# A change to a kernel

A Trainium2 kernel in raw Bass. Each change is traced through the code before it is run; then its result is given, and at the end why.

## The inputs

From the reference program:

~~~python
D_MODEL = 1024
BATCH = 1
SEQ = 512
DEPTH = 2
N_META = 16
ROPE_THETA = 500000.0
EPS = 1e-6
Q_BLOCK = 128
CHUNK = 128
NEG = -1e30
MLA_HEADS = 8
MLA_NOPE = 64
MLA_ROPE = 32
MLA_QK = MLA_NOPE + MLA_ROPE
MLA_V = 64
MLA_Q_RANK = 384
MLA_KV_RANK = 256
SSD_HEADS = 8
SSD_HEAD_DIM = 64
SSD_INNER = SSD_HEADS * SSD_HEAD_DIM
SSD_GROUPS = 2
SSD_STATE = 64
SSD_CONV = 5
SSD_CONV_CH = SSD_INNER + 2 * SSD_GROUPS * SSD_STATE
DIFF_HEADS = 4
DIFF_QK = 64
DIFF_V = 2 * DIFF_QK
DIFF_ROPE = DIFF_QK // 4
MLSTM_HEADS = 4
MLSTM_QK = 64
MLSTM_V = 128
D_MIX = MLA_HEADS * MLA_V + SSD_INNER + DIFF_HEADS * DIFF_V + MLSTM_HEADS * MLSTM_V
D_FF = -(-8 * D_MODEL // (3 * 256)) * 256
IN_COLS = sum(IN_SPLITS)
kernel_name = 'hybrid_mla_ssd_diff_mlstm_encoder'
~~~

The reference program's inputs, by name, type and shape:

~~~text
x: float32 [1, 512, 1024]
meta_tokens: float32 [16, 1024]
attn_norm_g: float32 [2, 1024]
w_in: float32 [2, 1024, 5056]
mla_q_norm_g: float32 [2, 384]
mla_kv_norm_g: float32 [2, 256]
mla_w_uq: float32 [2, 384, 768]
mla_w_ukv: float32 [2, 256, 1024]
mla_q_head_g: float32 [2, 96]
mla_k_head_g: float32 [2, 96]
mla_out_g: float32 [2, 512]
ssd_conv_w: float32 [2, 5, 768]
ssd_conv_b: float32 [2, 768]
ssd_dt_bias: float32 [2, 2, 8]
ssd_a_log: float32 [2, 2, 8]
ssd_d: float32 [2, 8]
ssd_norm_g: float32 [2, 512]
diff_q_head_g: float32 [2, 64]
diff_k_head_g: float32 [2, 64]
diff_lambda: float32 [2, 4, 64]
diff_out_g: float32 [2, 128]
mlstm_i_bias: float32 [2, 2, 4]
mlstm_f_bias: float32 [2, 2, 4]
mlstm_out_g: float32 [2, 128]
w_out: float32 [2, 2048, 1024]
ffn_norm_g: float32 [2, 1024]
w_ffn_in: float32 [2, 1024, 5632]
w_ffn_out: float32 [2, 2816, 1024]
~~~

## The kernel

This version passes the check below. Parts that the changes do not touch are left out, as marked.

~~~python
from contextlib import ExitStack
import numpy as np
import concourse.bass as bass
from concourse import mybir
FP32 = mybir.dt.float32
FP32R = mybir.dt.float32r
BF16 = mybir.dt.bfloat16
ALU = mybir.AluOpType
ACT = mybir.ActivationFunctionType
AX = mybir.AxisListType
DEPTH, D_MODEL, N_META, SEQ = 2, 1024, 16, 512
EPS, NEG = 1e-6, -1e30
P = 128
T = N_META + SEQ
# ... lines 15 to 31 left out
G_TWO, G_SSD, G_ML = 7, 15, 27
# ... lines 33 to 44 left out
N_GROUP = G_FOUT + KD
# ... lines 46 to 59 left out
    at, out = 0, {}
# ... lines 61 to 117 left out
        self.sem, self.per = sem, per
    def at(self, layer, k):
        return layer * self.per + k
def trunk(nc, x_t, w_stream, w_heads, params, consts, out):
    ctx = ExitStack()
    with ctx:
# ... lines 124 to 131 left out
        proj = sb("proj", [P, N_IN * T])
# ... lines 133 to 151 left out
        kh = sb("kh", [P, 2, T])
        rows = qh[:, 0, 0:T]
        rows2 = kh[0:64, 1, :]
# ... lines 155 to 162 left out
        par = sb("par", [P, DEPTH, N_PARAM])
        sums = sb("sums", [P, 4])
        negmax = sb("negmax", [P, 2])
        rowmax = sb("rowmax", [P, 2])
        rsum = sb("rsum", [P, 2])
        ea = sb("ea", [P, 1])
        lam_p = sb("lam_p", [P, 2, DIFF_QK])
        lam_s = sb("lam_s", [P, 2])
        lam_e = sb("lam_e", [P, 2])
        neg_lam = sb("neg_lam", [P, 1])
        gain_d = sb("gain_d", [P, 1])
        eps = sb("eps", [P, 1])
        den = sb("den", [P, NT])
        den2 = sb("den2", [P, NT])
        hs = sb("hs", [P, 4 * NT])
        pb = ctx.enter_context(nc.psum_tensor("pb", [P, 8, 512], FP32))
        def C(name, rows_=slice(0, P)):
            return con[rows_, CONST[name][0]:CONST[name][1]]
        def par_at(layer, name, i=0, n=1, rows_=slice(0, P)):
            a = PARAM[name][0] + i
            return par[rows_, layer, a:a + n]
        def tile_of(buf, k, a=0, b=T, rows_=slice(0, P)):
            return buf[rows_, k * T + a:k * T + b]
        def halves(ap):
# ... lines 187 to 192 stand in the diff
            p = bank_pair(g)
            return pb[:, 2 * p, 0:SEQ] if kept(layer, g) else pair(p)
        def of_group(layer, g, ap):
            cut = kept(layer, g)
            return ap[:, cut] if cut else halves(ap)
        def token_major(buf, tile0):
            return buf[:, tile0 * T:tile0 * T + NT * 512].rearrange("p (i f) -> p i f", f=512)
        x_tok = v_tok[:, 0:NT * 512].rearrange("p (i f) -> p i f", f=512)
        v_ml = v_tok[:, :].rearrange("p (i h v) -> p i h v", h=ML_H, v=ML_V + 1)
        o_ml = o_tok
        k_tok = mbuf[:, :, :].rearrange("p a b -> p (a b)").rearrange("p (i c) -> p i c", c=ML_H * ML_QK)
        b_tok = qh[:, 1, :].rearrange("p (i n) -> p i n", n=SSD_G * SSD_N)
        s_ssd = o_tok[:, 0:N_STATE, :]
        s_ml = proj[:, MV * T:MV * T + N_STATE * 4 * (ML_V + 1)].rearrange("p (k d c) -> p k d c", d=2, c=2 * (ML_V + 1))
        mask_at = CONST["mask"][0]
        efg = con[:, mask_at + P:mask_at + P + 3 * NT * NDEC].rearrange("p (a i r) -> p a i r", i=NT, r=NDEC)
        edges = tile_of(proj, EDGES, 0, 2 * N_STATE * NDEC).rearrange("p (d i r) -> p d i r", d=2, r=NDEC)
        perm_c = tile_of(proj, PERMS, 0, P)
        perm_2 = tile_of(proj, PERMS, P, 2 * P)
        perm_v = tile_of(proj, TURNS, 0, 4 * P).rearrange("p (j m) -> p j m", m=P)
        moving = proj_r[:, XS * T:(XS + 4) * T].rearrange("p (j t) -> p j t", t=T)
        def e_set(n):
            a, w = E_SETS[n % 2] * T, 4 * TILES[TILE_ORDER[n]][1]
            return proj[:, a:a + 4 * w].rearrange("p (b t) -> p b t", t=w)
# ... lines 217 to 229 left out
        MIXED = [ZT + f for f in range(4)] + [MO + f for f in range(4)] + [CQ + f for f in range(4)] + [DV + f for f in range(4)]
# ... lines 231 to 239 left out
        def k_head(hd):
            return (kh[:, 0, :], kh[:, 1, :], tile_of(proj, CM))[hd % 3]
# ... lines 242 to 286 left out
            return (None, (0, 2), (2, 4), (4, 6), (6, 8))[i]
        def value_part(i):
            return ((0, 2), (2, 4), (4, 6), (6, 7), (7, 8))[i]
        def out_part(layer, i):
            if layer == DEPTH - 1:
                return (None, (0, 3), (3, 6), (6, 8))[i]
            return (None, (0, 2), (2, 4), (4, 6), (6, 8))[i]
        OPENING = (("p", 0, 0), ("p", 1, 0), ("t", 0, 0), ("t", 1, 0), ("p", 2, 0), ("t", 2, 0), ("p", 3, 0), ("t", 3, 0), ("t", 4, 0),
                   ("p", 4, 0), ("v", 0, 0), ("v", 1, 0), ("p", 0, 1), ("p", 1, 1), ("v", 2, 0), ("v", 3, 0), ("p", 2, 1), ("v", 4, 0),
                   ("p", 3, 1), ("p", 4, 1))
        def opening(value, turned_out, prep):
            for what, k, hd in OPENING:
                if what == "p":
                    prep(k, hd)
                elif what == "t":
                    turned_out(k)
                else:
                    value(k)
        def prepare(prep, layer, n):
            hd, i = n // n_q(layer), n % n_q(layer)
            if hd + 2 < MLA_H:
                stages = ((), (3,), (4,), (0, 1), (2,)) if layer < DEPTH - 1 else ((3,), (4,), (0, 1), (2,))
                for stage in stages[i]:
                    prep(stage, hd + 2)
# ... lines 311 to 317 stand in the diff
                return 0
            if G_ML <= g < G_OUT2:
                return 3
            return 1 + g % 3
        def turn_bank(idx):
            return idx % 2 if idx < TR_OM else TURN + idx % 2
        def raw_slot(layer, s):
            return (layer * N_RAW + s + (s >= N_IN)) % RAW
        def slot_end(g):
            return g + 1 if g < G_FOUT else S_FOUT + 3 * (g - G_FOUT + 1)
        const_in = signal("const_in", 0)
        table_in = signal("table_in", 0)
        eps_ready = signal("eps_ready", 0)
        par_in = signal("par_in", 0)
        x_in = [signal(f"x_in{k}", 0) for k in range(KD)]
        cleared = signal("cleared", 0)
        loaded = [signal(f"loaded{s}", 0) for s in range(RAW)]
        head_in = [signal(f"head_in{s}", 1) for s in range(4)]
        lead_ready = signal("lead_ready", N_SLOT)
        split = signal("split", N_SLOT)
        mixed_lead = signal("mixed_lead", KM - 1)
        mixed = signal("mixed", KM)
        w_used = signal("w_used", N_SLOT)
        evac = signal("evac", N_GROUP)
# ... lines 342 to 351 left out
        conv_act = signal("conv_act", 6)
# ... lines 353 to 445 left out
        def _(sp):
# ... lines 447 to 454 left out
            def released(r):
                l, s = r // N_RAW, r % N_RAW
                return (v_ps.sem, v_ps.at(l, NT)) if s == N_IN else (split.sem, split.at(l, s + 1 if s < N_IN else s))
            def streamed(n):
                l, s = n // N_RAW, n % N_RAW
                return l * N_RAW + TILE_AT[s] if s < N_IN else n
            for n in range(DEPTH * N_RAW):
                l, s = n // N_RAW, n % N_RAW
                if n < RAW:
                    continue
                sp.wait_ge(*released(n - RAW))
                sp.dma_start(raw[:, n % RAW, :], w_stream[streamed(n), :, :]).then_inc(loaded[n % RAW].sem, 16)
                if s == N_IN:
                    sp.wait_ge(w_used.sem, w_used.at(l, N_IN))
                    for c in range(4):
                        sp.dma_start(w_head[:, c, :], w_heads[4 * l + c, :, :]).then_inc(head_in[c].sem, 16)
            for k in range(KD):
                sp.wait_ge(evac.sem, evac.at(DEPTH - 1, G_FOUT + k + 1))
                sp.dma_start(out[:, k, :], h[:, k, N_META:T]).then_inc(stored.sem, 16)
            sp.wait_ge(stored.sem, 16 * KD)
        @block.gpsimd
        def _(pool):
            nc.gpsimd.memset(v_tok[:, :], 0.0).then_inc(cleared.sem, 1)
            nc.gpsimd.memset(mbuf[:, :, :], 0.0).then_inc(cleared.sem, 1)
# ... lines 479 to 484 stand in the diff
                pool.wait_ge(lead_ready.sem, n + 1)
                nc.gpsimd.tensor_tensor(parts[:, n % PARTS, 1, :], w, parts[:, n % PARTS, 0, :].bitcast(FP32),
                                        ALU.subtract).then_inc(split.sem, 1)
            chained = [0]
            def link(ins):
                chained[0] += 1
                ins.then_inc(pool_chain.sem, 1)
                pool.wait_ge(pool_chain.sem, chained[0])
            def rotate(l, e):
                hd, side = PREPS[e]
                buf, half = k_head(hd) if side else qh[:, hd % 2, 0:T], MLA_ROPE // 2
                first, second, both = slice(64, 64 + half), slice(96, 96 + half), slice(MLA_NOPE, MLA_ROWS)
                pool.wait_ge(rs_used.sem, rs_used.at(l, 11 + e + 1))
                link(nc.gpsimd.tensor_tensor(rstd[second, :], buf[first, :], C("sin_m", first), ALU.mult))
                link(nc.gpsimd.tensor_tensor(rstd[first, :], buf[second, :], C("sin_m", second), ALU.mult))
                link(nc.gpsimd.tensor_tensor(buf[both, :], buf[both, :], C("cos_m", both), ALU.mult))
                nc.gpsimd.tensor_tensor(buf[both, :], buf[both, :], rstd[both, :], ALU.add).then_inc(roped.sem, 1)
                pool.wait_ge(roped.sem, roped.at(l, 8 + e + 1))
            def mixed_split(l, k):
                cut = slice(N_META if k >= KD and l == DEPTH - 1 else 0, T)
                lead, other = (ap[:, cut] for ap in mixed_parts(k))
                src = mixed_source(k)[:, cut]
                nc.gpsimd.tensor_scalar(lead, src, 1.0, None, ALU.mult).then_inc(mixed_lead.sem, 1)
                pool.wait_ge(mixed_lead.sem, mixed_lead.at(l, k + 1))
                nc.gpsimd.tensor_tensor(other, src, lead.bitcast(FP32), ALU.subtract).then_inc(mixed.sem, 1)
# ... lines 510 to 550 left out
            def ssd_skip(l, n):
                i = TILE_ORDER[n]
                pool.wait_ge(off_ready.sem, off_ready.at(l, n))
                nc.gpsimd.tensor_tensor(kh[:, 1, 0:512].rearrange("p (h v) -> p h v", v=SSD_P),
# ... lines 555 to 557 left out
            def ssd_carried(l, n):
# ... lines 559 to 561 left out
                if 0 < i < NT - 1:
                    link(nc.gpsimd.tensor_tensor(t, t, kh[:, 0, 0:512], ALU.add))
                nc.gpsimd.tensor_tensor(t, t, kh[:, 1, 0:512], ALU.add).then_inc(off_ready.sem, 1)
# ... lines 565 to 596 left out
            def ml_sum(l, n):
# ... lines 598 to 600 left out
                nc.gpsimd.tensor_tensor(o, o, kh[:, 1, 0:4 * (ML_V + 1)].rearrange("p (h v) -> p h v", v=ML_V + 1)[:, :, 0:ML_V],
# ... lines 602 to 614 left out
            for l in range(DEPTH):
                for s in range(G_SSD + 1):
# ... lines 617 to 626 left out
                for p in range(PIECES * (N_IN - G_SSD)):
                    if p % PIECES == 0 and G_SSD + p // PIECES + 1 < N_IN:
                        rest(l, G_SSD + p // PIECES + 1)
# ... lines 630 to 633 left out
                pool.wait_ge(evac.sem, evac.at(l, N_IN))
# ... lines 635 to 661 left out
        def _(pe):
# ... lines 663 to 674 left out
            def residual_sum(l, count):
                pe.wait_ge(added.sem, added.at(l, count * KD))
                product(0, C("ones"), rstd2, True, True).then_inc(res_sum.sem, 1)
            def split_product(l, g, k0, k1, operand):
                p = bank_pair(g)
                k_all = KF if g >= G_FOUT else KD
                for k in range(k0, k1):
                    s = g + k // KD if g < G_FOUT else S_FOUT + 3 * (g - G_FOUT) + k // KD
                    n = l * N_SLOT + s
                    if k % KD == 0:
                        pe.wait_ge(split.sem, n + 1)
                    c = k % KD
                    w_lead = parts[:, n % PARTS, 0, c * P:(c + 1) * P]
                    w_rest = parts[:, n % PARTS, 1, c * P:(c + 1) * P]
                    lead, rest = operand(k)
                    if kept(l, g):
                        o = group_sum(l, g)
                        nc.tensor.matmul(o, w_lead, lead[:, kept(l, g)], start=(k == 0), stop=False)
                        nc.tensor.matmul(o, w_lead, rest[:, kept(l, g)], start=False, stop=False)
                        last = nc.tensor.matmul(o, w_rest, lead[:, kept(l, g)], start=False, stop=(k == k_all - 1))
                    else:
                        product(p, w_lead, lead, k == 0, False)
                        product(p, w_lead, rest, False, False)
                        last = product(p, w_rest, lead, False, k == k_all - 1)
# ... lines 699 to 709 stand in the diff
                pe.wait_ge(tr_evac.sem, tr_evac.at(l, max(idx - 1, 0)))
                for f in range(4):
                    last = src(b, f, i)
                last.then_inc(tr_ready.sem, 1)
            def to_tokens(tile0):
                def one(b, f, i):
                    a, w = TILES[i]
                    return nc.tensor.transpose(pb[0:w, b, f * P:(f + 1) * P], tile_of(proj, tile0 + f, a, a + w), C("ident"))
                return one
            def to_features(buf):
                def one(b, f, i):
                    w = TILES[i][1]
                    return nc.tensor.transpose(pb[:, b, f * P:f * P + w], buf[0:w, i, f * P:(f + 1) * P],
                                               C("ident")[0:w, 0:w])
                return one
            def first_transposes(l, i):
                pe.wait_ge(conv_act.sem, conv_act.at(l, 6))
                pe.wait_ge(evac.sem, evac.at(l, G_TWO))
                out_transposes(l, TR_X + i, to_tokens(XS), i)
            def b_transposes(l):
                for i, (a, w) in enumerate(TILES):
                    o = pb[0:w, 2, i * P:(i + 1) * P] if i < NT - 1 else pb[0:w, 3, 0:P]
                    last = nc.tensor.transpose(o, tile_of(proj, BM, a, a + w), C("ident"))
# ... lines 733 to 739 stand in the diff
                pe.wait_ge(dt_ln.sem, dt_ln.at(l, 1))
                a0 = CONST["rowsel"][0]
                for i, (a, w) in enumerate(TILES):
                    o = i * NVC
                    nc.tensor.matmul(pb[0:w, 2, o:o + NVC], rows[:, a:a + w], con[:, a0:a0 + NVC], start=True, stop=False,
                                     skip_group_check=True)
                    last = nc.tensor.matmul(pb[0:w, 2, o + C_COL:o + C_COL + NDEC], rows2[:, a:a + w], lin2[0:64, :], start=False, stop=True,
                                            skip_group_check=True)
                last.then_inc(cols_ps.sem, 1)
            def edge_rows(l):
                pe.wait_ge(cols_ready.sem, cols_ready.at(l, 1))
                n = N_STATE * NDEC
                for d in range(2):
                    at = C("ident")[:, (P - 1, 0)[d]:(P, 1)[d]].to_broadcast([P, P])
                    last = nc.tensor.matmul(pb[:, 3, d * n:(d + 1) * n].rearrange("p (i r) -> p i r", r=NDEC), at,
                                            cols[:, d:d + N_STATE, 0:NDEC], start=True, stop=True)
                last.then_inc(edges_ps.sem, 1)
            def terms(l, n):
                if n == 0:
                    pe.wait_ge(tr_evac.sem, tr_evac.at(l, TR_X + NT))
                    product(0, perm_c, rows, True, False)
                    product(0, perm_2[0:64, :], rows2, False, True).then_inc(terms_ps.sem, 1)
                else:
# ... lines 763 to 820 left out
            def ssd_state(l, k):
                pe.wait_ge(evac.sem, evac.at(l, G_SSD))
# ... lines 823 to 832 left out
            def key_transposes(l, k):
                pe.wait_ge(evac.sem, evac.at(l, POS[MK + 1] + 1))
# ... lines 835 to 842 left out
            def value_transposes(l, i):
                pe.wait_ge(evac.sem, evac.at(l, POS[MV + 3] + 1))
# ... lines 845 to 863 left out
            def ml_state(l, k):
                if k == 0:
                    pe.wait_ge(evac.sem, evac.at(l, G_ML))
# ... lines 867 to 935 left out
            for l in range(DEPTH):
                for g in range(G_SSD):
                    if g == 0:
                        for k in range(KD):
                            pe.wait_ge(xg_ready.sem, xg_ready.at(l, k + 1))
                            pe.wait_ge(evac.sem, evac.at(l, 0))
# ... lines 942 to 962 left out
                for p in range(PIECES * (N_IN - G_SSD)):
# ... lines 964 to 967 left out
                    if p == PIECES * (G_ML - G_SSD):
# ... lines 969 to 971 left out
                    beside(l, G_SSD + p // PIECES, 0, xg_parts, ((k, k + KD // PIECES),))
# ... lines 973 to 1029 left out
                def turn(u):
# ... lines 1031 to 1033 left out
                    src, (a, w) = turn_source(l, u), TILES[-1]
                    step = P if i < NT - 1 else w
                    for j in range(NT - 1):
                        nc.tensor.transpose(pb[:, TURN, j * step:j * step + P], src[:, j * P:(j + 1) * P], C("ident"))
                    tail = pb[0:w, TAIL, i * P:(i + 1) * P] if i < NT - 1 else pb[0:w, TURN, (NT - 1) * w:(NT - 1) * w + P]
                    nc.tensor.transpose(tail, src[:, a:a + w], C("ident")).then_inc(t_ps.sem, 1)
# ... lines 1040 to 1060 left out
                def first_prep(stage, hd):
                    pe.wait_ge(evac.sem, evac.at(l, N_IN))
# ... lines 1063 to 1067 left out
                for n in range(n_att_m(l)):
# ... lines 1069 to 1071 left out
                    if i == 0 and hd >= 1:
                        pe.wait_ge(log_ready.sem, log_ready.at(l, RS_M + min(2 * (hd + 2), 2 * MLA_H)))
                        if hd == MLA_H - 1:
                            pe.wait_ge(evac.sem, evac.at(l, G_OUT1 + 1))
# ... lines 1076 to 1083 left out
                pe.wait_ge(evac.sem, evac.at(l, G_OUT1 + 2))
# ... lines 1085 to 1091 left out
                pe.wait_ge(evac.sem, evac.at(l, G_OUT1 + 3))
                added_norm_sum(l, SQ_A, 4, 3)
                pe.wait_ge(tr_evac.sem, tr_evac.at(l, TR_DV + NT))
                for u in range(diff_units(l)):
# ... lines 1096 to 1098 left out
                    if i == 0 and hp:
                        pe.wait_ge(evac.sem, evac.at(l, G_OUT1 + 3 + hp))
# ... lines 1101 to 1108 left out
                pe.wait_ge(evac.sem, evac.at(l, G_OUT2 - 1))
# ... lines 1110 to 1118 left out
                for k in range(KD):
                    pe.wait_ge(xg_ready.sem, xg_ready.at(l, KD + k + 1))
                    if k == 0:
                        pe.wait_ge(evac.sem, evac.at(l, G_FIN - 2))
# ... lines 1123 to 1126 left out
                for k in range(KF):
                    if k == 0:
                        pe.wait_ge(evac.sem, evac.at(l, G_FOUT - 2))
# ... lines 1130 to 1134 left out
        def _(act):
# ... lines 1136 to 1140 left out
            def square(l, s, src, rows_=slice(0, P)):
                act.wait_ge(sq_used.sem, sq_used.at(l, max(s - 1, 0)))
                dst = sq[rows_, s % 2, :]
                nc.scalar.activation(queried(l, dst) if s >= SQ_A else halves(dst), src, ACT.Square).then_inc(sq_ready.sem, 1)
# ... lines 1145 to 1201 left out
                act.wait_ge(o_ps.sem, o_ps.at(l, hd + 1))
                nc.scalar.activation(queried(l, out_mla(hd)), query_sums(l, across), ACT.Copy).then_inc(o_half.sem, 1)
            def out_square(l, f):
                act.wait_ge(o_evac.sem, o_evac.at(l, 2 * f + 2))
                square(l, SQ_A + f, queried(l, tile_of(mix_f, 12 + f)))
            def out_dif(l, hp):
                act.wait_ge(o_ps.sem, o_ps.at(l, MLA_H + hp + 1))
                nc.scalar.activation(queried(l, tile_of(proj, DV + hp)), query_sums(l), ACT.Copy).then_inc(o_evac.sem, 1)
                act.wait_ge(o_evac.sem, o_evac.at(l, MLA_H + hp + 1))
                square(l, SQ_O + hp, queried(l, tile_of(proj, DV + hp)))
            def log_dif(l, hp):
                act.wait_ge(rs_used.sem, rs_used.at(l, US_OD + hp))
                root_log(l, SQ_O + hp + 1, 3, DIFF_V, rstd2)
            def lead(l, s):
                l, s = l + s // N_SLOT, s % N_SLOT
                if l == DEPTH:
                    return
                n, r = l * N_SLOT + s, l * N_RAW + s + (s >= N_IN)
                act.wait_ge(loaded[r % RAW].sem, 16 * (r // RAW + 1))
                if n >= PARTS:
                    act.wait_ge(w_used.sem, n - PARTS + 1)
                if s == N_IN:
                    act.wait_ge(p_ps.sem, p_ps.at(l, 2 * MLA_H))
                nc.scalar.activation(parts[:, n % PARTS, 0, :], raw[:, r % RAW, :], ACT.Copy).then_inc(lead_ready.sem, 1)
# ... lines 1226 to 1232 stand in the diff
            def b_token_major(l):
                w = TILES[-1][1]
                act.wait_ge(b_ps.sem, b_ps.at(l, 1))
                nc.scalar.activation(qh[:, 1, 0:512], pb[:, 2, 0:512], ACT.Copy)
                nc.scalar.activation(b_tok[0:w, NT - 1, :], pb[0:w, 3, 0:P], ACT.Copy).then_inc(b_ready.sem, 1)
            def term_lead(l, n):
                act.wait_ge(fac_ready.sem, 1)
                act.wait_ge(terms_ps.sem, terms_ps.at(l, n + 1))
                act.wait_ge(terms_ready.sem, terms_ready.at(l, max(n - 1, 0)))
                b = F_BIAS if n == 0 else F_TILE + n - 1
                nc.scalar.activation(halves(tile_of(proj_r, LEADS[n % 2])), pair(n % 2), ACT.Identity,
                                     bias=fac[:, b:b + 1]).then_inc(terms_lead.sem, 1)
            def ssd_exp(l, n, d):
                w = TILES[TILE_ORDER[n]][1]
                e = e_set(n)
                act.wait_ge(d_ps.sem, d_ps.at(l, 2 * n + d + 1))
                if n >= 2:
                    act.wait_ge(y_ps.sem, y_ps.at(l, n - 1))
                nc.scalar.activation(e[0:w, 2 * d:2 * d + 2, 0:4 * w], pb[0:w, 2 * d:2 * d + 2, 0:4 * w], ACT.Exp).then_inc(d_exp.sem, 1)
            def key_copies(l, k):
                act.wait_ge(kt_ps.sem, kt_ps.at(l, k + 1))
                if k < 2:
                    ins = nc.scalar.activation(k_tok[:, 2 * k:2 * k + 2, :], pb[:, 7, 0:512].rearrange("p (i c) -> p i c", c=256), ACT.Copy)
                else:
# ... lines 1257 to 1287 left out
            def ml_scale(l, n, d):
# ... lines 1289 to 1293 left out
                for hd in range(ML_H):
                    num = kh[0:w, d, hd * (ML_V + 1):hd * (ML_V + 1) + ML_V]
# ... lines 1296 to 1298 left out
            def norm_square(l, j, c):
# ... lines 1300 to 1303 left out
                else:
                    act.wait_ge(evac.sem, evac.at(l, POS[tile] + 1))
# ... lines 1306 to 1314 left out
                elif what == "forward":
                    ml_scale(l, n, 0)
                elif what == "backward":
                    ml_scale(l, n, 1)
                elif what == "square":
                    norm_square(l, *n)
                elif what == "norm":
                    norm(l, n)
            act.wait_ge(par_in.sem, 16)
            act.wait_ge(eps_ready.sem, 1)
            for l in range(DEPTH):
                if l == 0:
                    nc.scalar.preload_act_table_set("natural_log_exp_and_others")
                    for k in range(KD):
                        act.wait_ge(x_in[k].sem, 16)
                        residual_square(l, 0, k)
                        if k < PARTS:
                            lead(l, k)
                lead(l, 2)
                residual_rstd(l, 0)
                nc.scalar.preload_act_table_set("silu_and_others")
                for g in range(1, G_SSD + 1):
                    if 1 < g < G_SSD:
                        lead(l, g + 1)
# ... lines 1339 to 1345 stand in the diff
                        act.wait_ge(dec_u.sem, dec_u.at(l, 1))
                        link(nc.scalar.activation(ebuf[d24, 1, :], ebuf[d24, 0, :], ACT.Abs))
                        link(nc.scalar.activation(ebuf[d24, 1, :], ebuf[d24, 1, :], ACT.Exp, scale=-1.0))
                        link(nc.scalar.activation(ea[d24, :], par_at(l, "a_log", rows_=d24), ACT.Exp))
                        nc.scalar.activation(ebuf[d24, 1, :], ebuf[d24, 1, :], ACT.Ln, bias=1.0).then_inc(dec_ln.sem, 1)
                        act.wait_ge(lam_sum.sem, lam_sum.at(l, 1))
                        nc.scalar.activation(lam_e[:, :], lam_s[:, :], ACT.Exp).then_inc(lam_exp.sem, 1)
                    if g == ZT + 2:
                        act.wait_ge(dt_ready.sem, dt_ready.at(l, 1))
                        nc.scalar.activation(rows2[32:32 + NDEC, :], mbuf[0:NDEC, 0, 0:T], ACT.Ln).then_inc(dt_ln.sem, 1)
                        nc.scalar.preload_act_table_set("silu_and_others")
                    if g > ZT + 1:
                        for t in range(ZT if g == ZT + 2 else g - 1, g):
                            act.wait_ge(evac.sem, evac.at(l, t + 1))
                            if t < MO:
                                nc.scalar.activation(tile_of(proj, t), tile_of(proj, t), ACT.Silu).then_inc(z_act.sem, 1)
                            else:
                                nc.scalar.activation(tile_of(proj, t), tile_of(proj, t), ACT.Tanh, scale=0.5).then_inc(o_tanh.sem, 1)
                    if g == 9:
                        first_token_major(l, 0)
                        first_token_major(l, 1)
                    if g == 10:
                        first_token_major(l, 2)
                        first_token_major(l, 3)
# ... lines 1370 to 1375 left out
                for p in range(PIECES * (N_IN - G_SSD)):
                    if p % PIECES == 0 and G_SSD + p // PIECES + 1 < N_IN:
                        lead(l, G_SSD + p // PIECES + 1)
# ... lines 1379 to 1467 left out
                for k in range(KD):
                    lead(l, S_OUT2 + k + 2)
                    act.wait_ge(evac.sem, evac.at(l, G_OUT2 + k + 1))
# ... lines 1471 to 1473 left out
                for j in range(KF):
                    lead(l, S_FIN + 2 * j + 2)
                    act.wait_ge(evac.sem, evac.at(l, G_FIN + 2 * j + 1))
                    nc.scalar.activation(ebuf[:, j % 2, :], ebuf[:, j % 2, :], ACT.Silu).then_inc(gsilu.sem, 1)
# ... lines 1478 to 1480 left out
                for s in range(S_FOUT + 2, N_SLOT + 2):
                    lead(l, s)
                    k = s - S_FOUT - 4
                    if k >= 0 and k % 3 == 0 and l + 1 < DEPTH:
                        act.wait_ge(evac.sem, evac.at(l, G_FOUT + k // 3 + 1))
                        residual_square(l + 1, 0, k // 3)
        @block.vector
        def _(dve):
# ... lines 1489 to 1495 left out
                g = par_at(l, name, k)
                link(nc.vector.tensor_scalar(lead, h[:, k, :], g, None, ALU.mult))
                nc.vector.scalar_tensor_tensor(out=rest, in0=h[:, k, :], scalar=g, in1=lead.bitcast(FP32), op0=ALU.mult,
                                               op1=ALU.subtract).then_inc(xg_ready.sem, 1)
            def add_square(l, s, k):
                n = KD * s + k
                dve.wait_ge(res_sq.sem, res_sq.at(l, n + 1))
                if k:
                    dve.wait_ge(added.sem, added.at(l, n))
                    nc.vector.tensor_tensor(rstd2[:, :], rstd2[:, :], sq[:, k % 2, :], ALU.add).then_inc(added.sem, 1)
                else:
                    nc.vector.tensor_copy(rstd2[:, :], sq[:, 0, :]).then_inc(added.sem, 1)
            def mixed_split(l, k):
                cut = slice(N_META if l == DEPTH - 1 else 0, T)
                lead, rest = (ap[:, cut] for ap in mixed_parts(k))
                src = tile_of(proj, MIXED[k])[:, cut]
                link(nc.vector.tensor_copy(lead, src))
                nc.vector.tensor_tensor(rest, src, lead.bitcast(FP32), ALU.subtract).then_inc(mixed.sem, 1)
            def scale_out(l, g, dst):
                dve.wait_ge(w_used.sem, w_used.at(l, slot_end(g)))
                nc.vector.tensor_tensor(of_group(l, g, dst), group_sum(l, g), of_group(l, g, rstd[:, :]), ALU.mult).then_inc(evac.sem, 1)
            def residual(l, g, k):
                dve.wait_ge(w_used.sem, w_used.at(l, slot_end(g)))
# ... lines 1519 to 1528 stand in the diff
                    a, b = max(0, -s), T - max(0, s)
                    ins = nc.vector.scalar_tensor_tensor(out=acc[:, a:b], in0=src[:, a + s:b + s],
                                                         scalar=par_at(l, "conv_w", f * TAPS + mid + s), in1=acc[:, a:b],
                                                         op0=ALU.mult, op1=ALU.add)
                    if s == shifts[-1]:
                        ins.then_inc(conv_ready.sem, 1)
                    else:
                        link(ins)
            def normed(l, src, gain, rows_=slice(0, P), count=True):
                ins = nc.vector.scalar_tensor_tensor(out=src, in0=src, scalar=gain, in1=rstd2[rows_, :], op0=ALU.mult, op1=ALU.mult)
                return ins.then_inc(rs_used.sem, 1) if count else ins
            def normed_out(l, src, gain, count=True):
                at = queried(l, src)
                ins = nc.vector.scalar_tensor_tensor(out=at, in0=at, scalar=gain, in1=queried(l, rstd2[:, :]), op0=ALU.mult, op1=ALU.mult)
                return ins.then_inc(rs_used.sem, 1) if count else ins
            def from_transposes(l, idx, dst, i, f_major=False, op=None):
                dve.wait_ge(tr_ready.sem, tr_ready.at(l, idx + 1))
                w = TILES[i][1]
                b = turn_bank(idx)
                src = pb[:, b, :].rearrange("p (f t) -> p f t", f=4)[:, :, 0:w] if f_major else pb[0:w, b, 0:512]
                op(dst, src).then_inc(tr_evac.sem, 1)
            def copy(dst, src):
                return nc.vector.tensor_copy(dst, src)
# ... lines 1552 to 1660 left out
                e = e_set(n)[0:w, 0:2, 0:4 * w].rearrange("p b (j t) -> p b j t", t=w)
                dve.wait_ge(both_ready.sem, both_ready.at(l, n + 1))
                dve.wait_ge(cb_ps.sem, cb_ps.at(l, n + 1))
                nc.vector.tensor_tensor(e, e, pb[0:w, 0:2, 0:w].unsqueeze(2).to_broadcast([w, 2, 4, w]), ALU.mult).then_inc(m_ready.sem, 1)
            def ssd_carried(l, n):
                i = TILE_ORDER[n]
                w = TILES[i][1]
                dve.wait_ge(off_ps.sem, off_ps.at(l, n + 1))
                dve.wait_ge(off_ready.sem, off_ready.at(l, n))
                dve.wait_ge(y_ps.sem, y_ps.at(l, n))
                dirs = [d for d in range(2) if state_before(i, d) is not None]
                for d in dirs:
                    t = (o_tok[0:w, NT - 1, :] if d == dirs[0] else kh[0:w, 0, 0:512]).rearrange("p (g j v) -> p g j v", g=SSD_G, v=SSD_P)
                    off = pb[0:w, 2:4, 256 * d:256 * d + 256].rearrange("p g (j v) -> p g j v", v=SSD_P)
                    f = efg[0:w, 1, i, SSD_H * d:SSD_H * d + SSD_H].rearrange("p (g j) -> p g j", g=SSD_G)
                    last = nc.vector.tensor_tensor(t, off, over(f, SSD_P), ALU.mult)
                last.then_inc(off_scaled.sem, 1)
            def ssd_gate(l, n):
                a, w = TILES[TILE_ORDER[n]]
                z = proj[:, ZT * T:(ZT + 4) * T].rearrange("p (f t) -> p f t", t=T)[:, :, a:a + w]
                dve.wait_ge(z_act.sem, z_act.at(l, 4))
                dve.wait_ge(y_ps.sem, y_ps.at(l, n + 1))
                nc.vector.tensor_tensor(z, z, pb[:, 6, :].rearrange("p (f t) -> p f t", t=P)[:, :, 0:w], ALU.mult).then_inc(y_gated.sem, 1)
            def ssd_state(l, k):
# ... lines 1685 to 1691 stand in the diff
                    dve.wait_ge(s_ready.sem, s_ready.at(l, k))
                    link(nc.vector.tensor_tensor(s.rearrange("p (d j v) -> p d j v", d=2, v=SSD_P),
                                                 s_ssd[:, k - 1, :].rearrange("p (d j v) -> p d j v", d=2, v=SSD_P),
                                                 over(gs[:, k - 1, :, :], SSD_P), ALU.mult))
                    nc.vector.tensor_tensor(s, s, pb[:, 7, 0:512], ALU.add).then_inc(s_ready.sem, 1)
            def ssd_job(l, what, n):
                if what == "moving":
                    term(l, n + 1)
                    decays(l)
                elif what == "weigh":
                    ssd_weigh(l, n)
                elif what == "carried":
                    ssd_carried(l, n)
                elif what == "output":
                    ssd_gate(l, n)
                elif what == "state":
                    ssd_state(l, n)
            def ml_state(l, k):
                dve.wait_ge(c_ps.sem, c_ps.at(l, k + 1))
                if k == 0:
                    nc.vector.tensor_copy(s_ml[:, 0, :, :], pb[:, 4:6, 0:2 * (ML_V + 1)]).then_inc(c_ready.sem, 1)
                    return
                dve.wait_ge(g_ready.sem, g_ready.at(l, 1))
                dve.wait_ge(c_ready.sem, c_ready.at(l, k))
# ... lines 1716 to 1728 left out
            def ml_combine(l, n, d):
                i = TILE_ORDER[n]
                w = TILES[i][1]
                all_cols = kh[0:w, d, 0:4 * (ML_V + 1)]
# ... lines 1733 to 1792 left out
            for l in range(DEPTH):
                if l:
                    dve.wait_ge(w_used.sem, w_used.at(l, 0))
                for k in range(KD):
                    if l == 0:
                        dve.wait_ge(x_in[k].sem, 16)
                    else:
                        dve.wait_ge(evac.sem, evac.at(l - 1, G_FOUT + k + 1))
                    gains(l, k, "attn_g", xg_parts)
                    if l and k == 1:
                        add_square(l, 0, KD - 1)
                if l == 0:
                    for k in range(KD):
                        add_square(l, 0, k)
                dve.wait_ge(rs_ready.sem, rs_ready.at(l, RS_A + 1))
                d24 = slice(0, NDEC)
                for g in range(G_SSD):
                    scale_out(l, g, tile_of(proj, g))
                    if g < 6:
                        dve.wait_ge(evac.sem, evac.at(l, g + 1))
                        conv(l, g)
                    if g == MISC:
                        dve.wait_ge(table_in.sem, 16)
                        dve.wait_ge(evac.sem, evac.at(l, MISC + 1))
                        nc.vector.tensor_scalar(ebuf[d24, 0, :], tile_of(proj, MISC, rows_=d24), par_at(l, "bias", rows_=d24),
                                                C("sign", d24), ALU.add, ALU.mult).then_inc(dec_u.sem, 1)
                        lam = par_at(l, "lam", 0, 4 * DIFF_QK).rearrange("p (a b) -> p a b", b=DIFF_QK)
                        link(nc.vector.tensor_tensor(lam_p[:, :, :], lam[:, 0:4:2, :], lam[:, 1:4:2, :], ALU.mult))
                        nc.vector.reduce_sum(lam_s[:, :], lam_p[:, :, :], axis=AX.X).then_inc(lam_sum.sem, 1)
                        if l == 0:
                            row_factors()
# ... lines 1824 to 1830 stand in the diff
                        link(nc.vector.scalar_tensor_tensor(out=sp, in0=u, scalar=0.0, in1=ln, op0=ALU.max, op1=ALU.add))
                        nc.vector.tensor_scalar(mbuf[d24, 0, 0:T], sp, 1e-37, None, ALU.max).then_inc(dt_ready.sem, 1)
                        link(nc.vector.tensor_scalar(dec, sp, ea[d24, :], -1.0, ALU.mult, ALU.mult))
                        link(nc.vector.tensor_copy(ig, tile_of(proj, MISC, rows_=slice(32, 32 + NDEC))))
                        link(nc.vector.tensor_scalar(ig, ig, par_at(l, "i_bias", rows_=d24), None, ALU.add))
                        link(nc.vector.memset(ebuf[d24, 0, :], 0.0))
                        zero = ebuf[d24, 0, :]
                        link(nc.vector.tensor_tensor_scan(rows[0:NDEC, :], dec, zero, 0.0, ALU.add, ALU.add))
                        link(nc.vector.tensor_tensor_scan(rows[32:32 + NDEC, ::-1], dec[:, ::-1], zero, 0.0, ALU.add, ALU.add))
                        link(nc.vector.tensor_tensor_scan(rows[64:64 + NDEC, :], dec, ig, NEG, ALU.add, ALU.max))
                        nc.vector.tensor_tensor_scan(rows[96:96 + NDEC, ::-1], dec[:, ::-1], ig[:, ::-1], NEG, ALU.add,
                                                     ALU.max).then_inc(rows_ready.sem, 1)
                        dve.wait_ge(rows_ready.sem, rows_ready.at(l, 1))
                        dve.wait_ge(lam_exp.sem, lam_exp.at(l, 1))
                        link(nc.vector.scalar_tensor_tensor(out=neg_lam[:, :], in0=lam_e[:, 0:1], scalar=-1.0, in1=lam_e[:, 1:2],
                                                            op0=ALU.mult, op1=ALU.add))
                        link(nc.vector.tensor_tensor(neg_lam[:, :], neg_lam[:, :], par_at(l, "lambda_init", 0), ALU.subtract))
                        link(nc.vector.tensor_tensor(gain_d[:, :], par_at(l, "diff_out_g"), par_at(l, "lambda_init", 1), ALU.mult))
                    if g == 10:
                        column_copies(l)
                    if g == 11:
                        decay_arguments(l)
                    if g >= 12:
                        term(l, g - 12)
                term(l, 3)
                for p in range(PIECES * (N_IN - G_SSD)):
                    if p % PIECES == 0 and p:
                        g = G_SSD + p // PIECES - 1
# ... lines 1859 to 1887 left out
                def mlstm_turned(i):
                    def gate(dst, src):
                        return nc.vector.scalar_tensor_tensor(out=dst, in0=src, scalar=par_at(l, "ml_out_g"), in1=dst,
# ... lines 1891 to 1955 left out
                for k in range(KD):
                    residual(l, G_OUT2 + k, k)
                    dve.wait_ge(evac.sem, evac.at(l, G_OUT2 + k + 1))
# ... lines 1959 to 1961 left out
                for j in range(KF):
# ... lines 1963 to 1967 left out
                    dve.wait_ge(evac.sem, evac.at(l, G_FIN + 2 * j + 2))
# ... lines 1969 to 2114 left out
~~~

## The check

Each version is built for the chip and then run in the instruction-level simulator with its race detector on. The run must end, and the outputs must be finite and agree with the reference within bounds. A version can fail by a data race, a semaphore race, a deadlock, NaN or inf, wrong values, a read of memory that it has not written, or a refusal by the build. The simulator fills memory that was never written with NaN and refuses most reads of bytes that still belong to an earlier tile.

## Change 1, to the kernel above

~~~diff
--- before.py
+++ after.py
@@ -187,6 +187,9 @@
             return ap.rearrange("p (a b) -> p a b", b=HALF)
         def pair(p, rows_=slice(0, P)):
             return pb[rows_, 2 * p:2 * p + 2, 0:HALF]
+        def tap_sums(f):
+            p = bank_pair(f)
+            return pb[:, 2 * p:2 * p + 2, :].rearrange("p a b -> p (a b)")[:, 0:T]
         def kept(layer, g):
             return slice(N_META, T) if layer == DEPTH - 1 and g >= G_OUT1 else None
         def group_sum(layer, g):
@@ -311,7 +314,7 @@
         TURN, TAIL = 4, 5
         def bank_pair(g):
             if G_TWO <= g < G_SSD:
-                return 2 + g % 2
+                return 2 + (g + 1) % 2
             if G_SSD <= g < G_ML:
                 return 2
             if g == G_OUT2 - 1:
@@ -479,6 +482,7 @@
             nc.gpsimd.memset(qh[:, :, :], 0.0).then_inc(cleared.sem, 1)
             nc.gpsimd.memset(cols[:, :, :], 0.0).then_inc(cleared.sem, 1)
             nc.gpsimd.memset(o_tok[:, :, :], 0.0).then_inc(cleared.sem, 1)
+            nc.gpsimd.memset(rows2, 0.0).then_inc(cleared.sem, 1)
             def rest(l, s):
                 n = l * N_SLOT + s
                 w = raw[:, raw_slot(l, s), :]
@@ -699,11 +703,13 @@
                     if c == KD - 1 or k == k_all - 1:
                         last.then_inc(w_used.sem, 1)
             def dense(l, g, operand):
-                pe.wait_ge(evac.sem, evac.at(l, max(g - (1 if G_TWO <= g < G_SSD else 2), 0)))
+                pe.wait_ge(evac.sem, evac.at(l, max(g - (1 if G_TWO + 2 <= g < G_SSD else 2), 0)))
+                if 3 <= g < 9:
+                    pe.wait_ge(conv_act.sem, conv_act.at(l, g - (3 if g < G_TWO + 2 else 2) + 1))
                 split_product(l, g, 0, KF if g >= G_FOUT else KD, operand)
             def beside(l, g, j, operand, chunks):
                 if chunks[j][0] == 0 and chunks[j][1] > 0:
-                    pe.wait_ge(evac.sem, evac.at(l, g))
+                    pe.wait_ge(evac.sem, evac.at(l, g - 1 if g == G_SSD else g))
                 split_product(l, g, *chunks[j], operand)
             def out_transposes(l, idx, src, i):
                 b = turn_bank(idx)
@@ -733,7 +739,7 @@
                 last.then_inc(b_ps.sem, 1)
             def columns(l):
                 pe.wait_ge(table_in.sem, 16)
-                pe.wait_ge(cleared.sem, 5)
+                pe.wait_ge(cleared.sem, 6)
                 pe.wait_ge(perm_ready.sem, perm_ready.at(l, 1))
                 pe.wait_ge(b_ready.sem, b_ready.at(l, 1))
                 pe.wait_ge(rows_ready.sem, rows_ready.at(l, 1))
@@ -1226,7 +1232,7 @@
             def first_token_major(l, i):
                 w = TILES[i][1]
                 act.wait_ge(tr_ready.sem, tr_ready.at(l, TR_X + i + 1))
-                act.wait_ge(cleared.sem, 5)
+                act.wait_ge(cleared.sem, 6)
                 if i == NT - 1:
                     act.wait_ge(perm_ready.sem, perm_ready.at(l, 1))
                 nc.scalar.activation(x_tok[0:w, i, :], pb[0:w, turn_bank(TR_X + i), 0:512], ACT.Copy).then_inc(tr_evac.sem, 1)
@@ -1339,7 +1345,7 @@
                     if 0 <= g - 2 < 6:
                         f = g - 2
                         act.wait_ge(conv_ready.sem, conv_ready.at(l, f + 1))
-                        nc.scalar.activation(tile_of(proj, f), kh[:, f % 2, :], ACT.Silu).then_inc(conv_act.sem, 1)
+                        nc.scalar.activation(tile_of(proj, f), tap_sums(f), ACT.Silu).then_inc(conv_act.sem, 1)
                     if g == ZT + 1:
                         nc.scalar.preload_act_table_set("natural_log_exp_and_others")
                         d24 = slice(0, NDEC)
@@ -1519,10 +1525,8 @@
                 now = of_group(l, g, h[:, k, :])
                 nc.vector.tensor_tensor(now, now, group_sum(l, g), ALU.add).then_inc(evac.sem, 1)
             def conv(l, f):
-                if f >= 2:
-                    dve.wait_ge(conv_act.sem, conv_act.at(l, f - 1))
                 mid = TAPS // 2
-                acc, src = kh[:, f % 2, :], tile_of(proj, f)
+                acc, src = tap_sums(f), tile_of(proj, f)
                 link(nc.vector.tensor_scalar(acc, src, par_at(l, "conv_w", f * TAPS + mid), par_at(l, "conv_b", f), ALU.mult, ALU.add))
                 shifts = [s for s in range(-mid, mid + 1) if s]
                 for s in shifts:
@@ -1685,7 +1689,7 @@
                 dve.wait_ge(l_ps.sem, l_ps.at(l, k + 1))
                 s = s_ssd[:, k, :]
                 if k == 0:
-                    dve.wait_ge(cleared.sem, 5)
+                    dve.wait_ge(cleared.sem, 6)
                     nc.vector.tensor_copy(s, pb[:, 7, 0:512]).then_inc(s_ready.sem, 1)
                 else:
                     dve.wait_ge(g_ready.sem, g_ready.at(l, 1))
@@ -1824,7 +1828,7 @@
                             column_table()
                     if g == MISC + 2:
                         dve.wait_ge(conv_act.sem, conv_act.at(l, 6))
-                        dve.wait_ge(cleared.sem, 5)
+                        dve.wait_ge(cleared.sem, 6)
                         dve.wait_ge(dec_ln.sem, dec_ln.at(l, 1))
                         u, ln = ebuf[d24, 0, :], ebuf[d24, 1, :]
                         dec, sp, ig = kh[d24, 0, :], mbuf[d24, 1, 0:T], rows2[d24, :]
~~~

### Trace

1. Hunks in order.
- `tap_sums(f)`: new view of banks 2p and 2p+1 flattened, first T = 528 fp32 columns, p = `bank_pair(f)`.
- `bank_pair`: pair parity for groups 7 to 14 flips.
- Pool: a sixth `cleared` increment, after a memset of `rows2` = `kh[0:64, 1, :]`.
- `dense`: the one-group evac wait starts at g = 9 instead of 7, and a `conv_act` wait is added for g = 3..8.
- `beside`: group 15 waits for evac 14 instead of 15.
- `cleared` waits go 5 → 6 in `columns`, `first_token_major`, DVE `ssd_state` and the MISC+2 block.
- ACT Silu reads `tap_sums(f)` instead of `kh[:, f % 2, :]`.
- `conv`: accumulates in PSUM; its own wait on `conv_act` goes.

2. Bank table. By `return 1 + g % 3`, groups 0..6 take pairs 1,2,3,1,2,3,1. By `2 + (g + 1) % 2`, group 7 takes pair 2, 8 pair 3, 9 pair 2, 10 pair 3, 13 pair 2, 14 pair 3. Group 15 takes pair 2. Pair p is banks 2p and 2p+1. Taps for f = 0..5 therefore use banks 2-3, 4-5, 6-7, 2-3, 4-5, 6-7, each in its own group's pair.

3. Are the operands legal? 528 fp32 are 2112 bytes, spilling 16 columns into the second bank. The one-bank limit concerns a matmul output; the Trainium skill (Advanced Engine Details) says an instruction may read several PSUM banks, and the banks of a partition adjoin. Writes are fp32. Each tap operation has `in0=src[...]` in SBUF and only `in1=acc[:, a:b]` in PSUM, so the one-PSUM-input limit of VectorE holds. The Silu reads 528 elements from PSUM on ScalarE. GpSimd touches `rows2` only, which is SBUF. Legal.

4. Does `conv` overwrite sums still being evacuated? `scale_out(l, g, ...)` reads the pair, increments evac, and `dve.wait_ge(evac.sem, evac.at(l, g + 1))` precedes `conv(l, g)`. The first operation writes all 528 columns, including columns 264..511 that no matmul of the group wrote, before any tap reads `acc`. Every intermediate operation is a `link`; the last increments `conv_ready`. The Silu waits for `conv_ready` f+1. No unwritten byte is read.

5. Can PE overwrite taps that ACT still reads? For g = 3..8 the inner condition `g < G_TWO + 2` is g < 9, hence always true, so the wait is conv_act ≥ g-2.
- g = 3, pair 1: last tap user f = 0, waits for 1.
- g = 4: f = 1, waits for 2. g = 5: f = 2, waits for 3.
- g = 6, pair 1: f = 3, waits for 4.
- g = 7, pair 2: f = 4, waits for 5.
- g = 8, pair 3: f = 5, waits for 6.
Each matches. Group 9 in pair 2 follows group 7 and waits for evac 8; group 10 waits for 9, group 14 for 14 (user 12, evac 13). Groups 7 and 8 wait for evac 5 and 6, and their predecessors 4 and 5 are counted by exactly those. Covered.

6. Bank collisions among neighbours? While DVE runs `conv(f)`, PE group f has already waited for Silu f-3, so ACT can only be on f-1 or f-2, in other pairs. PE can be on f+1 or f+2, again other pairs; f+3 waits for Silu f. This also replaces the removed wait `conv_act.at(l, f - 1)`. Group 0 of layer 1 starts after `pe.wait_ge(evac.sem, evac.at(l, 0))`, so the preceding layer's pairs are evacuated. Closed.

7. Do the accumulation bits suffer? VectorE writes leave `has_written` alone, as the Trainium skill's PSUM page states. The next group in the pair begins with `product(p, w_lead, lead, k == 0, False)`, whose start overwrites. DVE writes only after the group is finished (`w_used`).

8. A cycle? `lead(l, 2)` after the opening leads, with `k < PARTS`, suggests few parts slots; test PARTS = 2. ACT at loop g issues `lead(l, g + 1)`, which needs groups 0..g-1 used. Group g-1 needs Silu f = g-4, issued at ACT loop g-2. At g = 4: lead 5 needs group 3, which needs Silu 0, done at loop 2. At g = 7: lead 8 needs group 6, which needs Silu 3, done at loop 5. At g = 9: lead 10 needs group 8 with Silu 5, done at loop 7. DVE at g = 8 waits for conv_act 6, also from loop 7. A larger PARTS only loosens this. No cycle.

9. Group 15 and the flipped pairs. `beside` at g = 15 waits for evac 14, that is groups 0..13; the last user of pair 2 is 13. Right. Group 14 now sits in banks 6-7, which SSD uses: `ssd_state` uses bank 7 and waits for evac `G_SSD` = 15. The output in bank 6 is read by `ssd_gate`; its PE writer is left out. Its weights come from `ssd_weigh`, with `m_ready` on the DVE queue after `scale_out(14)`; VectorE's queue is strict FIFO. If the output's matmuls consume those weights after a wait on `m_ready`, those matmuls are ordered. The line that waits is left out, but nothing printed contradicts it.

10. Banks 2-3 after the taps: `b_transposes` and `columns` use them. The last tap there is f = 3 and the last group 6. `first_transposes` waits for conv_act 6 and evac 7, and `columns` waits for later signals. The exact place of `b_transposes` is left out, but PE group 8 already requires conv_act 6, and group 9 evac 8.

11. `kh` loses its full-height first write. Who reads unwritten bytes? `rows2` rows outside the decay rows are read by `columns` and by `product(0, perm_2[0:64, :], rows2, ...)`. The new memset covers partitions 0..63 over all 528 columns. DVE waits for `cleared` 6 before writing `ig` there; ACT writes rows 32 up after `dt_ready`, later on that chain; PE waits for 6 in `columns`. In layer 1 those bytes hold earlier finite work, which the old arrangement's conv would have replaced; whether the coefficients of unused rows are zero is in left-out tables.

12. Other `kh` readers: `ssd_skip` writes `kh[:, 1, 0:512]` before the add reads it. The middle-tile add reads `kh[:, 0, 0:512]`, written with w = 128 by `ssd_carried`. `dec` is written before the scans read it. `rotate` reads `buf[both, :]`, including rows 80..95 between its halves; the writer of `k_head` is left out. The same path serves `tile_of(proj, CM)`, so a full-row writer is plausible but not shown. This is the main remaining risk: an unwritten gap would hold NaN.

13. The `cleared` count: six increments in Pool order, and every printed wait asks for 6. A left-out wait at 5 would no longer cover the sixth memset, but the printed `rows2` accesses have their own.

14. Weighing: no printed line fails. The riskiest new access is PE's rewriting of a tap pair, closed by `conv_act.at(l, g - (3 if g < G_TWO + 2 else 2) + 1)`; the residue is the unseen writers of `kh` and bank 6. The forecast is a pass.

Verdict before the run: it passes the check (chance of passing: 79 in 100).

### Result

The version passed the check. It also gave the right result on a Trainium2 chip.

## Why change 1 passed

A near version read memory that it had not written, or went out of bounds:

~~~text
RuntimeError: Attempt to read data for sbuf tensor kh (id: 24) accessed memory that's partially uninitialized
~~~

From that version to this one:

~~~diff
--- before.py
+++ after.py
@@ -483,4 +483,5 @@
             nc.gpsimd.memset(cols[:, :, :], 0.0).then_inc(cleared.sem, 1)
             nc.gpsimd.memset(o_tok[:, :, :], 0.0).then_inc(cleared.sem, 1)
+            nc.gpsimd.memset(rows2, 0.0).then_inc(cleared.sem, 1)
             def rest(l, s):
                 n = l * N_SLOT + s
@@ -739,5 +740,5 @@
             def columns(l):
                 pe.wait_ge(table_in.sem, 16)
-                pe.wait_ge(cleared.sem, 5)
+                pe.wait_ge(cleared.sem, 6)
                 pe.wait_ge(perm_ready.sem, perm_ready.at(l, 1))
                 pe.wait_ge(b_ready.sem, b_ready.at(l, 1))
@@ -1232,5 +1233,5 @@
                 w = TILES[i][1]
                 act.wait_ge(tr_ready.sem, tr_ready.at(l, TR_X + i + 1))
-                act.wait_ge(cleared.sem, 5)
+                act.wait_ge(cleared.sem, 6)
                 if i == NT - 1:
                     act.wait_ge(perm_ready.sem, perm_ready.at(l, 1))
@@ -1689,5 +1690,5 @@
                 s = s_ssd[:, k, :]
                 if k == 0:
-                    dve.wait_ge(cleared.sem, 5)
+                    dve.wait_ge(cleared.sem, 6)
                     nc.vector.tensor_copy(s, pb[:, 7, 0:512]).then_inc(s_ready.sem, 1)
                 else:
@@ -1828,5 +1829,5 @@
                     if g == MISC + 2:
                         dve.wait_ge(conv_act.sem, conv_act.at(l, 6))
-                        dve.wait_ge(cleared.sem, 5)
+                        dve.wait_ge(cleared.sem, 6)
                         dve.wait_ge(dec_ln.sem, dec_ln.at(l, 1))
                         u, ln = ebuf[d24, 0, :], ebuf[d24, 1, :]
~~~

Moving the taps to `tap_sums(f)` removes the writes that used to fill `kh`. Before the change, `acc` was `kh[:, f % 2, :]`, so the odd convolutions wrote every partition of `kh[:, 1, :]`, and `rows2 = kh[0:64, 1, :]` was fully initialised by accident. Afterwards the printed writers of `rows2` fill only `rows2[d24, :]` and `rows2[32:32 + NDEC, :]`, while `columns` and `product(0, perm_2[0:64, :], rows2, False, True)` use all 64 partitions.

`nc.gpsimd.memset(rows2, 0.0)` supplies the other rows. The raised wait in the MISC+2 block puts the memset before DVE fills `ig`, and ACT's logarithm follows through `dt_ready`; the raised wait in `columns` covers the PE read.

The near version lacks the memset and stops on `kh`, "partially uninitialized". The message names no instruction; the first such read is likely the matmul on `rows2` in `columns`. A memset with the waits left at 5 is not run. The rule that unwritten memory may as a rule not be read comes from the check and the message.

PSUM reuse is the other risk. The new `conv_act` wait in `dense` keeps PE out of a tap pair until its Silu is done, g = 3 to 8 waiting for 1 to 6.

The trace in hindsight. Step 11 decided it: it found the lost full-height write and the memset that replaces it. One number in step 5 is false: "group 14 for 14". The line `g - (1 if G_TWO + 2 <= g < G_SSD else 2)` gives 13, which covers groups 0 to 12 and so still covers the earlier user, 12. Step 8 assumes PARTS = 2 and that `MISC + 2` is 8; neither constant is printed. Steps 9, 10, 11 and 12 lean on left-out lines: the writer of bank 6, the place of `b_transposes`, the coefficient tables and the writer of `k_head`. The pass settles, for this build, that no unwritten `kh` row is read by `rotate` and that no cycle or race arises from the new waits.

To carry over. When a scratch buffer's full-height writer moves to other memory, check every later view of that buffer for rows which only the old writer filled, and order any replacement memset before both the partial writers and the readers.
